# A change to a kernel

A Trainium2 kernel in Tile. Each change is traced through the code before it is run; then its result is given, and at the end why.

## The inputs

From the reference program:

~~~python
D_MODEL = 2048
BATCH = 1
SEQ = 1024
DEPTH = 1
DEC_BATCH = 8
DEC_SEQ = 1
PAST_LEN = 4096
PAGE_SIZE = 128
ATT_HEADS = 8
ATT_KV_HEADS = 2
ATT_HEAD_DIM = 128
ATT_WIDTH = ATT_HEADS * ATT_HEAD_DIM
ATT_KV_WIDTH = ATT_KV_HEADS * ATT_HEAD_DIM
ATT_SCALE = ATT_HEAD_DIM ** -0.5
IDX_HEADS = 16
IDX_DIM = 64
IDX_SCALE = (IDX_HEADS * IDX_DIM) ** -0.5
TOPK_MAX = 256
Q_BLOCK = 128
ML_HEADS = 4
ML_QK_DIM = 128
ML_V_DIM = 256
ML_WIDTH = ML_HEADS * ML_V_DIM
ML_CHUNK = 64
MIX_WIDTH = ATT_WIDTH + ML_WIDTH
RMS_EPS = 1e-6
IN_SIZES = (ATT_WIDTH, ATT_KV_WIDTH, ATT_KV_WIDTH, IDX_HEADS * IDX_DIM, IDX_DIM, IDX_HEADS, ATT_WIDTH,
            ML_HEADS * ML_QK_DIM, ML_HEADS * ML_QK_DIM, ML_WIDTH, ML_HEADS, ML_HEADS, ML_WIDTH, ML_WIDTH)
IN_WIDTH = sum(IN_SIZES)
kernel_name = "hymba_dsa_mlstm_decoder_step"
_drawn_inputs = setup_inputs
def setup_inputs(seed: int = 0) -> dict:
    key = jax.random.key(seed)
    ks = jax.random.split(key, 20)
    n_pages = PAST_LEN // PAGE_SIZE
    used = DEC_BATCH * n_pages
    n_pool = used + max(1, used // 4)
    f32 = jnp.float32
    page_table = jax.random.permutation(ks[0], n_pool)[:used].reshape(DEC_BATCH, n_pages).astype(jnp.int32)
    return {
        'x_prompt': jax.random.normal(ks[1], (BATCH, SEQ, D_MODEL), f32),
        'x_sample': jax.random.normal(ks[2], (DEC_BATCH, DEC_SEQ, D_MODEL), f32),
        'cache_k': jax.random.normal(ks[3], (DEPTH, n_pool, PAGE_SIZE, ATT_KV_HEADS, ATT_HEAD_DIM), f32),
        'cache_v': jax.random.normal(ks[4], (DEPTH, n_pool, PAGE_SIZE, ATT_KV_HEADS, ATT_HEAD_DIM), f32),
        'cache_idx_k': jax.random.normal(ks[5], (DEPTH, n_pool, PAGE_SIZE, IDX_DIM), f32),
        'state_C': 0.1 * jax.random.normal(ks[6], (DEPTH, DEC_BATCH, ML_HEADS, ML_V_DIM, ML_QK_DIM), f32),
        'state_n': 0.5 * jax.random.normal(ks[7], (DEPTH, DEC_BATCH, ML_HEADS, ML_QK_DIM), f32),
        'state_m': jax.random.normal(ks[8], (DEPTH, DEC_BATCH, ML_HEADS), f32),
        'page_table': page_table,
        'norm_w': 1.0 + 0.01 * jax.random.normal(ks[9], (DEPTH, D_MODEL), f32),
        'w_in': jax.random.normal(ks[10], (DEPTH, D_MODEL, IN_WIDTH), f32) * D_MODEL ** -0.5,
        'b_igate': 0.1 * jax.random.normal(ks[11], (DEPTH, ML_HEADS), f32),
        'b_fgate': 3.0 + 0.1 * jax.random.normal(ks[12], (DEPTH, ML_HEADS), f32),
        'ml_norm_w': 1.0 + 0.01 * jax.random.normal(ks[13], (DEPTH, ML_WIDTH), f32),
        'w_out': jax.random.normal(ks[14], (DEPTH, MIX_WIDTH, D_MODEL), f32) * MIX_WIDTH ** -0.5,
        'final_norm_w': 1.0 + 0.01 * jax.random.normal(ks[15], (D_MODEL,), f32),
    }
def setup_inputs(seed=0):
    import zlib
    import numpy as np
    out = dict(_drawn_inputs(seed))
    spreads = {}
    factors = {'norm_w': 3.364,
     'ml_norm_w': 200.0,
     'final_norm_w': 161.337,
     'b_igate': 2.965,
     'cache_k': 3.484,
     'cache_v': 3.563,
     'cache_idx_k': 3.615}
    for name, (base, spread) in spreads.items():
        noise = np.random.default_rng([zlib.crc32(name.encode()), seed]).standard_normal(out[name].shape)
        drawn = base * np.exp(spread * noise) if base else spread * noise
        out[name] = __import__('jax').numpy.asarray(drawn.astype(out[name].dtype))
    for name, factor in factors.items():
        out[name] = (out[name] * factor).astype(out[name].dtype)
    return out
~~~

## The kernel

This version passes the check below. Parts that the changes do not touch are left out, as marked.

~~~python
from contextlib import ExitStack
import numpy as np
import concourse.bass as bass
import concourse.tile as tile
from concourse import bacc, mybir
F32 = mybir.dt.float32
F32R = mybir.dt.float32r
BF16 = mybir.dt.bfloat16
I32 = mybir.dt.int32
AF = mybir.ActivationFunctionType
OP = mybir.AluOpType
AX = mybir.AxisListType
PSUM = bass.MemoryType.PSUM
D = 2048
S = 1024
NB = 8
# ... lines 17 to 36 left out
T_MV = 9
T_AK = 17
T_AV = 19
T_AQ = 21
T_MQ = 29
T_MK = 33
T_G = 37
T_AZ = 53
NT = 61
T_PRE = 58
# ... lines 47 to 81 left out
class Job:
    def __init__(self, name, start, end, weight, gen, *conds):
        self.name, self.start, self.end, self.weight, self.gen, self.conds = name, start, end, weight, gen, conds
class Lane:
# ... lines 86 to 89 left out
        self.done = set()
# ... lines 91 to 108 left out
    def step(self, now, amount=1.0):
        self.now = now
        self.debt -= amount
        while self.debt < 0:
            if self.cur is None and not self._ready():
                self.debt = 0.0
                return
            self.debt += self._next()
    def ensure(self, name):
        while name not in self.done:
            assert self.cur is not None or self.jobs, name
            self._next()
def body(tc, A, stop=None):
    nc = tc.nc
    V, SC, G, PE, SY = nc.vector, nc.scalar, nc.gpsimd, nc.tensor, nc.sync
    ctx = ExitStack()
    fix = ctx.enter_context(tc.tile_pool(name="fix", bufs=1))
    psj = ctx.enter_context(tc.tile_pool(name="psj", bufs=1, space=PSUM))
    psg = ctx.enter_context(tc.tile_pool(name="psg", bufs=5, space=PSUM))
    wst = ctx.enter_context(tc.tile_pool(name="wst", bufs=3))
# ... lines 129 to 135 left out
    def spin(n):
        p = psg.tile([128, 512], F32, name="bank")
        for _ in range(n):
            PE.matmul(p[:, :256], cmask[:, :128], cmask, start=True, stop=True)
    onesf = fix.tile([128, 128], F32, name="onesf")
    V.memset(onesf, 1.0)
    early = ExitStack()
    ear = early.enter_context(tc.tile_pool(name="ear", bufs=1, side="right"))
# ... lines 144 to 148 left out
    idxs = ear.tile([128, NB, 2], I32, name="idxs")
# ... lines 150 to 154 left out
    dec = fix.tile([128, T_G, NB], F32, name="dec")
    rstd = fix.tile([128, R], F32, name="rstd")
    pin = tc.keep_in_program_order
# ... lines 158 to 175 left out
    def wload(src, cols, pool, raws, bufs, tag=""):
# ... lines 177 to 179 left out
        def load(s, queue=SY):
            return queue.dma_start(raw[:, s, :cols], src[:, s])
# ... lines 182 to 185 left out
    def wsplit(src, cols, pool, raws, bufs, tie=False, tag=""):
        H, L, load, cast = wload(src, cols, pool, raws, bufs, tag)
# ... lines 188 to 192 left out
    evctx = ExitStack()
    evp = evctx.enter_context(tc.tile_pool(name="evp", bufs=6))
    xctx = ExitStack()
    xp = xctx.enter_context(tc.tile_pool(name="xp", bufs=1))
    xH = [xp.tile([128, R], F32R, name=f"xH{k}") for k in range(KT)]
    xL = [xp.tile([128, R], F32R, name=f"xL{k}") for k in range(KT)]
    def row_rstd(accs, out, n, r, tie=False):
        m = (n + 127) // 128
        p = bank()
        for c in range(m):
            w = min(128, n - c * 128)
            for x, acc in enumerate(accs):
                m1 = PE.matmul(p[:w, c:c + 1], acc[:, c * 128:c * 128 + w], onesf[:, 0:1],
# ... lines 206 to 214 left out
        G.tensor_tensor(r[:, :m], r[:, :m], mhalf.to_broadcast([128, m]), OP.pow)
        yield
        for c4 in range(0, m, 4):
            p = bank()
            n4 = min(512, n - c4 * 128)
            for c in range(c4, min(m, c4 + 4)):
                w = min(128, n - c * 128)
                m1 = PE.transpose(p[:, (c - c4) * 128:(c - c4) * 128 + w], r[:w, c:c + 1].to_broadcast([w, 128]),
# ... lines 223 to 227 left out
    x0ctx = ExitStack()
    x0 = x0ctx.enter_context(tc.tile_pool(name="x0", bufs=3))
# ... lines 230 to 234 left out
    def xbegin():
# ... lines 236 to 241 left out
        for _, _, load, _ in ws:
# ... lines 243 to 246 left out
        for _, _, load, _ in ws:
# ... lines 248 to 279 left out
    def chunks(t):
        return CHQ if T_IQ <= t < T_MV else CH
    def load_norms(t):
        j = t - T_AZ
        out = []
        for c0, cn in CH:
            cp = min(cn, S - c0)
            rb = evp.tile([128, CN], F32, name="ev")
            SY.dma_start(rb[:, :cp], rcS[j // 4][j % 4, c0:c0 + cp].partition_broadcast(128))
            out.append(rb)
        return out
    def evac(t, ps, cols, pool=None, norms=None):
# ... lines 292 to 294 left out
        for c, (c0, cn) in enumerate(chs):
            if full is not None:
                e = full[:cols, c0:c0 + cn]
            elif t < T_MV:
# ... lines 299 to 301 left out
            if T_MK <= t < T_G:
# ... lines 303 to 306 left out
            if t < T_G and c + 1 == len(chs):
                G.tensor_copy(dec[:cols, t, :], e[:, cp:cn])
            if t == T_MISC:
                pass
            elif t < T_MV:
# ... lines 312 to 316 left out
                for z in range(2):
                    for x, hl in enumerate((H, L)):
# ... lines 319 to 327 left out
            elif t < T_AQ:
# ... lines 329 to 331 left out
            elif t < T_MQ:
                j = t - T_AQ
                SY.dma_start(aqS[j // 4][(j % 4) * 128:(j % 4 + 1) * 128, c0:c0 + cp], e[:, :cp])
            elif t < T_G:
                j = t - T_MQ
# ... lines 337 to 349 left out
            elif t < T_AZ and (t - T_G) % 2 == 0:
                j = 8 + (t - T_G) // 2
# ... lines 352 to 354 left out
            elif t < T_AZ:
                j = 8 + (t - T_G) // 2
# ... lines 357 to 361 left out
                G.tensor_tensor(e, sg, e, OP.mult)
                G.tensor_tensor(s2, s2, e, OP.mult)
                SY.dma_start(gateS[j * 128:(j + 1) * 128, c0:c0 + cn], s2)
            else:
                late.append((c0, cn, cp, e))
        for c, (c0, cn, cp, e) in enumerate(late):
# ... lines 368 to 374 left out
            G.tensor_tensor(e, e, rb, OP.mult)
# ... lines 376 to 387 left out
    def index_weights(ev):
        for b4 in range(2):
            p = bank().rearrange("p (a b) -> p a b", a=4)
            for j in range(4):
                c0 = (b4 * 4 + j) * 128
                PE.transpose(p[:, j, :NMISC], ev[:NMISC, c0:c0 + 128], ident[:NMISC, :NMISC])
# ... lines 394 to 397 left out
    def job_index(groups):
        with tc.tile_pool(name="ix", bufs=2) as px:
# ... lines 400 to 415 left out
            for blocks in groups:
                n = len(blocks)
                Sv = []
                for i in blocks:
                    W = (i + 1) * 128
                    s = px.tile([128, S], F32, name="s")
                    Sv.append(s)
                    for h in range(16):
                        qi = qis[nq]
                        for c0, cn in cuts(W):
                            p = bank()
                            for x in range(2):
                                PE.matmul(p[:, :cn], qi[:, h % 4, :], ki[x][:, c0:c0 + cn], start=(x == 0), stop=(x == 1))
# ... lines 429 to 456 left out
                for q, i in enumerate(blocks):
# ... lines 458 to 462 left out
                for q, i in enumerate(blocks):
# ... lines 464 to 467 left out
                    tops.append(px.tile([128, S], BF16, name="qi", bufs=2))
# ... lines 469 to 471 left out
                for bit in range(30, -1, -1):
                    pin(V.tensor_scalar(cand, Tt, 1 << bit, None, OP.bitwise_or))
                    W0, W1 = ((i + 1) * 128 for i in blocks)
                    src = tops if bit >= 16 else Sv
                    V.tensor_scalar(junk2[:, :W1], src[1][:, :W1], cand[:, 1:2].bitcast(F32), None, OP.is_ge)
                    SC.activation(junk2[:, :W1], junk2[:, :W1], AF.Copy, accum_out=cnt[:, 1:2])
                    if bit >= 16:
                        V.tensor_scalar(junk[:, :W0], src[0][:, :W0], cand[:, 0:1].bitcast(F32), None, OP.is_ge)
                        SC.activation(junk[:, :W0], junk[:, :W0], AF.Copy, accum_out=cnt[:, 0:1])
                    else:
                        V.tensor_scalar(junk[:, :W0], src[0][:, :W0], cand[:, 0:1].bitcast(F32), None,
# ... lines 483 to 486 left out
                del tops, src
# ... lines 488 to 490 left out
                for q, i in enumerate(blocks):
# ... lines 492 to 506 left out
    def job_att():
        vctx.close()
        early.close()
        blocks = [(0, i) for i in range(7, -1, -1)] + [(1, i) for i in range(8)]
        pairs = [(g, i, hp) for g, i in blocks for hp in range(2)]
        with tc.tile_pool(name="at", bufs=2) as pa:
# ... lines 513 to 520 left out
            def load_v(g):
                vt = []
                for x in range(2):
                    vt.append(pa.tile([128, 512], F32, name="pP", bufs=6))
                    SY.dma_start(vt[x], avS[g][:, x * 512:x * 512 + 512])
                return vt
            def split_v(vt):
                vH, vL = (pa.tile([128, 8, 128], F32R, name=f"v{x}", bufs=1) for x in "HL")
                for b4 in range(2):
                    p = bank().rearrange("p (a b) -> p a b", a=4)
                    for j in range(4):
                        PE.transpose(p[:, j, :], vt[b4][:, j * 128:j * 128 + 128], ident)
# ... lines 533 to 552 left out
            def scores(pair, x, S2):
# ... lines 554 to 560 left out
                for hh in range(2):
# ... lines 562 to 564 left out
                    for z, (a_, b_) in enumerate(((qH, kH), (qH, kL), (qL, kH))):
                        PE.matmul(p[:, :cn], a_[:, h, :], b_[:, c0:c0 + cn], start=(z == 0), stop=(z == 2))
# ... lines 567 to 569 left out
                    S2["P"][hh].append(P)
            def soft(pair, S2):
                g, i, hp = pair
                cs = cuts((i + 1) * 128)
                for hh in range(2):
# ... lines 575 to 578 left out
                    for x, (c0, cn) in enumerate(cs):
# ... lines 580 to 584 left out
            def start():
                return {"st": [pa.tile([128, 6], F32, name="st", bufs=4) for _ in range(2)], "P": [[], []]}
            def groups(pair):
# ... lines 588 to 590 left out
                n0 = sum((k2 + kn) * 128 <= cs[0][1] for k2, kn in gs)
                return gs[:n0], gs[n0:]
            def values(pair, S2, gs):
# ... lines 594 to 597 left out
                for k2, kn in gs:
                    pt = bank()
                    for kk in range(kn):
                        c0 = (k2 + kk) * 128
                        x = int(c0 >= cs[0][1])
                        for hh in range(2):
                            PE.transpose(pt[:, kk * 256 + hh * 128:kk * 256 + hh * 128 + 128],
# ... lines 605 to 609 left out
                    for kk in range(kn):
                        ks_ = slice(kk * 256, kk * 256 + 256)
                        for z, (a_, b_) in enumerate(((vH, pH), (vH, pL), (vL, pH))):
                            PE.matmul(oT[:, :256], a_[:, k2 + kk, :], b_[:, ks_],
                                      start=(k2 + kk == 0 and z == 0), stop=(k2 + kk == i and z == 2))
            cost = [1.0 + (i + 1) * 0.5 for _, i, _ in pairs]
# ... lines 616 to 622 stand in the diff
            now = start()
            scores(pairs[0], 0, now)
            scores(pairs[0], 1, now)
            soft(pairs[0], now)
            yield 2
            for n, pair in enumerate(pairs):
# ... lines 629 to 655 left out
                if nxt is None or nxt[0] != g:
                    p = bank()
                    PE.transpose(p[:32, :128], cur["rc"].rearrange("p h i -> p (h i)"), ident)
# ... lines 659 to 668 left out
    def job_gates():
        gT = fix.tile([128, 3, 32], F32, name="gT")
        mlc["gT"] = gT
        with tc.tile_pool(name="gt", bufs=1) as pg:
# ... lines 673 to 699 left out
            for x in range(2):
                PE.transpose(pe[:1, x * 32:x * 32 + 32], e2[:, x:x + 1], ident[:32, :32])
# ... lines 702 to 711 left out
            PE.transpose(pc[:32, 0:1], mm[:, 0].rearrange("p h c -> p (h c)"), ident[:1, :1])
# ... lines 713 to 726 left out
            for x, src in enumerate((g, t2, b)):
                PE.transpose(p[:, x, :32], src, ident[:32, :32])
            V.tensor_copy(gT, p[:, 0:3, :32])
            yield 500
    def job_ml():
        gT = mlc["gT"]
        with tc.tile_pool(name="ml", bufs=2) as pm:
# ... lines 734 to 745 left out
            def load(c, h0):
# ... lines 747 to 750 left out
                SY.dma_start(rb.rearrange("p x h t -> p (x h t)"),
                             rowS[c, h0 // 2].rearrange("x h t -> (x h t)").partition_broadcast(128))
# ... lines 753 to 765 left out
            def prep(c, h0, qk, vT, dk, d, qt):
                pS = bank().rearrange("p (a b) -> p a b", a=4)
                for hh in range(2):
                    PE.matmul(pS[:, hh, :], qk[:, 2 + hh, :], qk[:, hh, :], start=True, stop=True)
                for hh in range(2):
                    PE.transpose(pS[:, 2 + hh, :], qk[:, 2 + hh, :], ident)
                if c < NT0 // 128:
                    pv = vT.rearrange("p (h x) t -> p h (x t)", h=2)
                else:
                    pv = bank().rearrange("p (a b) -> p a b", a=2)
                    for x in range(4):
                        PE.transpose(pv[:, x // 2, (x % 2) * 128:(x % 2) * 128 + 128], vT[:, x, :], ident)
# ... lines 778 to 785 left out
                G.tensor_copy(aH[:, :, 256:258], onec)
                G.tensor_scalar(aL[:, :, 256:258], onec, 0.0, None, OP.mult)
                return c, h0, dk, qt, ((dH, aH), (dH, aL), (dL, aH)), ((kH, aH), (kH, aL), (kL, aH))
            def main(c, h0, dk, qt, dv, kv):
                nds = []
                for hh in range(2):
                    h = h0 + hh
                    nd = bank()[:, :258]
                    if c:
                        PE.matmul(nd, qt[:, hh, :], C[:, h, :], start=True, stop=False)
                    for z, (l, r) in enumerate(dv):
                        PE.matmul(nd, l[:, hh, :], r[:, hh, :], start=(c == 0 and z == 0), stop=(z == 2))
                    nds.append(nd)
                    cu = bank()[:, :258]
                    for z, (l, r) in enumerate(kv):
                        PE.matmul(cu, l[:, hh, :], r[:, hh, :], start=(z == 0), stop=(z == 2))
# ... lines 802 to 816 left out
                G.tensor_scalar(st[:, 3], st[:, 2], 1.0 / 256, EPS, OP.mult, OP.add)
                G.tensor_tensor(st[:, 4], st[:, 3], mhalf.to_broadcast([128, 2]), OP.pow)
                G.tensor_tensor(st[:, 5], st[:, 4], st[:, 1], OP.mult)
                hms = []
                for hh in range(2):
                    hms.append(pm.tile([128, 256], F32, name="hm"))
                    V.tensor_scalar(hms[hh], nds[hh][:, :256], st[:, 5, hh:hh + 1], None, OP.mult)
                return c, h0, hms
            def tail(c, h0, hms):
                tsl = slice(c * 128, (c + 1) * 128)
                pH = bank().rearrange("p (a b) -> p a b", a=4)
                for hh in range(2):
                    for x in range(2):
                        PE.transpose(pH[:, hh * 2 + x, :], hms[hh][:, x * 128:x * 128 + 128], ident)
# ... lines 831 to 835 left out
            for _ in range(5):
# ... lines 837 to 840 left out
            ld.append(load(*steps[2]))
# ... lines 842 to 844 left out
            for n in range(len(steps)):
# ... lines 846 to 848 left out
                if n + 3 < len(steps):
                    ld.append(load(*steps[n + 3]))
# ... lines 851 to 853 left out
                    if n + 2 < len(steps):
                        dcs = [decay(*ld.pop(0))]
                    yield 1
            tail(*mid)
# ... lines 858 to 874 stand in the diff
            iqs = pd.tile([64, 16, NB], F32, name="iqs", bufs=1)
            g8 = pd.tile([128, 8], F32, name="g8", bufs=1)
            SY.dma_start(g8, A["cst"][:, C_G8:C_G8 + 8])
# ... lines 878 to 884 left out
            SY.dma_start(wib, miscS[64:80, S:R].partition_broadcast(128))
# ... lines 886 to 890 left out
            def fetch(m):
                if m < NB * 4:
                    kp = pd.tile([128, 4, 128], F32, name="kp", bufs=3)
                    pin(G.indirect_dma_start(out=kp.rearrange("p r k -> p (r k)"), out_offset=None, in_=A["cik"],
                                             in_offset=bass.IndirectOffsetOnAxis(ap=idx[:, m:m + 1], axis=0)))
                    kps.append(kp)
# ... lines 897 to 900 left out
            for b in range(NB):
                ps = bank()
                for c in range(4):
# ... lines 904 to 911 left out
                    for r in range(4):
                        PE.matmul(ps[:, c * 128:c * 128 + 128], kp[:, r, :], bd[:, r].rearrange("p g h -> p (g h)"),
# ... lines 914 to 919 left out
            for b in range(NB):
                PE.matmul(pn[0:1, b * 16:b * 16 + 16], dec[0:64, T_MISC, b:b + 1], iqs[:, :, b], start=True, stop=True)
# ... lines 922 to 926 left out
    def job_dsel():
        NP1 = NPG + 1
        with tc.tile_pool(name="dq", bufs=1, side="right") as pd:
            sp = pd.tile([128, NB, NP1], F32, name="sp")
            pti = pd.tile([128, NB * NPG], I32, name="pti")
            SY.dma_start(pti, A["pt"].partition_broadcast(128))
# ... lines 933 to 941 left out
            def total(src):
                with nc.allow_low_precision("counts"):
                    V.tensor_reduce(cb, src, AX.X, OP.add)
                p = bank()
                PE.matmul(p[:, :NB], onesb, cb, start=True, stop=True)
# ... lines 947 to 971 left out
            def ranks(m):
                mf = m.rearrange("p b g -> p (b g)")
                p1 = bank()
                PE.matmul(p1[:, :NB * NP1], trib, mf, start=True, stop=True)
                p2 = bank()
                PE.matmul(p2[:, :NB * NP1], onesb, mf, start=True, stop=True)
# ... lines 978 to 999 left out
            pti2 = pd.tile([128, 2, 256], I32, name="ri")
            ptf = pd.tile([128, 2, 256], BF16, name="ptf")
            V.tensor_scalar(pti2[:, 0], pti[:, 0:256], 4, None, OP.arith_shift_right)
            V.tensor_scalar(pti2[:, 1], pti[:, 0:256], 15, None, OP.bitwise_and)
            V.tensor_copy(ptf, pti2)
            yield 5000
            i16 = cst[:, C_I16:C_I16 + 16].unsqueeze(1).to_broadcast([128, 16, 16])
            ph = bank()
            for b in range(NB):
                for u in range(2):
                    ug = slice(u * 16, u * 16 + 16)
                    oa = pd.tile([128, 16, 16], BF16, name="oa", bufs=1)
# ... lines 1012 to 1019 left out
                                        ptf[:, x, c0:c0 + 16].unsqueeze(2).to_broadcast([128, 16, 16]), OP.mult)
                    V.tensor_scalar(ob[:, :, 0], ob[:, :, 0], cst[:, C_PIX:C_PIX + 1], None, OP.mult)
                    for g in range(16):
# ... lines 1023 to 1028 stand in the diff
            V.tensor_copy(rb, pv[:, :, 2, :])
            V.scalar_tensor_tensor(ra, pv[:, :, 1, :], 16.0, rb, OP.mult, OP.add)
            V.tensor_copy(rb, pv[:, :, 0, :])
            V.scalar_tensor_tensor(ra, ra, 128.0, rb, OP.mult, OP.add)
# ... lines 1033 to 1035 left out
            SY.dma_start(idxs, slotS.rearrange("b (u p) -> p b u", p=128), allow_slow_non_contiguous=True)
            yield 2000
    def job_dml():
        with tc.tile_pool(name="dm", bufs=1, side="right") as pd:
            gi = pd.tile([128, 2, 4, NB], F32, name="gi")
            SY.dma_start(gi[:, 0], miscS[80:84, S:R].partition_broadcast(128))
            SY.dma_start(gi[:, 1], miscS[84:88, S:R].partition_broadcast(128))
            bb = pd.tile([128, 2, 4], F32, name="bb")
            SY.dma_start(bb, A["bg"].partition_broadcast(128))
# ... lines 1045 to 1047 left out
            SY.dma_start(m0, A["sm"].partition_broadcast(128))
            for _ in range(4):
                yield 2000
            pin(V.tensor_tensor(gi, gi, bb.unsqueeze(3).to_broadcast([128, 2, 4, NB]), OP.add))
            ig, lf = gi[:, 0], gi[:, 1]
# ... lines 1053 to 1066 left out
            mq = dec[:, T_MQ:T_MQ + 4, :]
            mk = dec[:, T_MK:T_MK + 4, :]
# ... lines 1069 to 1073 left out
            for _ in range(3):
                yield 2000
            pn = bank()
            PE.matmul(pn[:, :32], onesf, qn.rearrange("p h b -> p (h b)"), start=True, stop=True)
# ... lines 1078 to 1082 left out
            with tc.tile_pool(name="dv", bufs=1, side="right") as pr:
                rows(pr, lambda j: kw[:, j] if j < 4 else mq[:, j - 4], krowS)
            yield 6000
            ho = pd.tile([128, 4, 2, NB], F32, name="ho")
            with tc.tile_pool(name="dc", bufs=2, side="right") as pc:
                def fetch(b, u):
                    bc = pc.tile([128, 2, 2, 128], F32, name="bc")
                    for x in range(2):
                        SY.dma_start(bc[:, x].rearrange("p a b -> p (a b)"),
                                     krowS[b, x * 512 + u * 256:x * 512 + u * 256 + 256].partition_broadcast(128))
# ... lines 1093 to 1096 left out
                for b in range(NB):
                    for u in range(2):
# ... lines 1099 to 1101 left out
                        for y in range(2):
                            h = u * 2 + y
                            pin(SC.activation(Cb[:, y], Cb[:, y], AF.Copy, scale=aa[:, h, b:b + 1]))
                            for x in range(2):
                                V.scalar_tensor_tensor(Cb[:, y, x], bc[:, 0, y], dec[:, T_MV + h * 2 + x, b:b + 1],
# ... lines 1107 to 1117 left out
            pq = bank()
            PE.matmul(pq[:, :64], onesf, h2.rearrange("p a b c -> p (a b c)"), start=True, stop=True)
            qv = pq[:, :64].rearrange("p (h x b) -> p h x b", h=4, x=2)
            V.tensor_copy(t1, qv[:, :, 0])
            V.tensor_tensor(t1, qv[:, :, 1], t1, OP.add)
            V.tensor_scalar(t1, t1, 1.0 / 256, EPS, OP.mult, OP.add)
            G.tensor_tensor(t1, t1, mhalf.unsqueeze(2).to_broadcast([128, 4, NB]), OP.pow)
# ... lines 1125 to 1130 stand in the diff
            c64 = pd.tile([64, 2, 64], F32, name="c64")
            cc = pd.tile([64, 2], F32, name="cc")
            for x in range(2):
                V.tensor_tensor(c64[:, x].rearrange("p (b h) -> p b h", h=8),
                                cntp[0:64, x].unsqueeze(2).to_broadcast([64, NB, 8]),
                                ident[0:64, 0:64].rearrange("p (b h) -> p b h", h=8), OP.mult)
            V.tensor_reduce(cc, c64, AX.X, OP.add)
            bias = pd.tile([64, 256], F32, name="bias")
            SY.dma_start(bias, A["cst"][:64, C_I256:C_I256 + 256])
# ... lines 1140 to 1172 stand in the diff
                    v = V.tensor_tensor(jk.rearrange("p (v h) d -> p v h d", v=2),
                                    kg[u].rearrange("p (v d) -> p v d", v=2).unsqueeze(2).to_broadcast([128, 2, 4, 128]),
                                    qb.rearrange("p (v h) d -> p v h d", v=2), OP.mult)
                    pin(v)
                    V.tensor_reduce(lT[:, u, b * 8:b * 8 + 8], jk, AX.X, OP.add)
                V.tensor_tensor(kn[:, b, :].rearrange("p (v h) -> p v h", v=2),
# ... lines 1179 to 1185 stand in the diff
            pn = bank()
            PE.matmul(pn[:64, 0:1], kn.rearrange("p b h -> p (b h)"), onesf[:, 0:1], start=True, stop=True)
            st = pd.tile([64, 8], F32, name="st")
            P = pd.tile([64, 256], F32, name="P")
# ... lines 1190 to 1202 left out
            p3 = bank()
            for u in range(2):
                PE.transpose(p3[:, u * 64:u * 64 + 64], P[:, u * 128:u * 128 + 128], ident[:64, :64])
            PE.matmul(p3[:, 128:192], pb, ident[:64, :64], start=True, stop=True)
# ... lines 1207 to 1223 stand in the diff
                                PT[:, 2, b * 8:b * 8 + 8].rearrange("p (v h) -> p v h", v=2),
                                dec[:, T_AV:T_AV + 2, b].unsqueeze(2).to_broadcast([128, 2, 4]), OP.mult)
            V.tensor_tensor(ot, po[:, :64].rearrange("p (b h) -> p h b", b=NB), kn.rearrange("p b h -> p h b"), OP.add)
# ... lines 1227 to 1232 stand in the diff
        return "att" in lanes[0].done
    def ix_free():
        return "index" in lanes[0].done
    def ix_weight(blocks):
        w = [(i + 1) * 128 for i in blocks]
        return (sum(16 * (x * 1.53 + 100) + 7.0 * x for x in w) + 6000 + 15 * (w[0] * 0.3 + w[1] * 0.3 + 900)
                + 16 * (w[0] * 1.3 + w[1] * 0.95 + 850))
# ... lines 1240 to 1251 stand in the diff
    pb0 = None
    def mixload(ci, k, pool, tie=False):
        c0, cn = CB[ci]
        h = pool.tile([128, cn], F32R, name=f"mH{k}", bufs=1)
# ... lines 1256 to 1259 left out
        src = attS[k // 4][(k % 4) * 128:(k % 4 + 1) * 128] if k < 8 else hS[(k - 8) * 128:(k - 7) * 128]
        SY.dma_start(h.bitcast(F32), src[:, c0:c0 + cn])
# ... lines 1262 to 1275 left out
    def wsrc(t, q):
        return A["wm"][q] if t == 0 else A["wa"][t - 1 if t < T_MV else t - 9, q]
    def mm(ps, cols, t, q, c, H, L, between={}):
        c0, cn = chunks(t)[c]
        for k in range(4):
# ... lines 1281 to 1284 left out
            for w_, x_, z in ((H, xH, 0), (H, xL, 1), (L, xH, 2)):
                m = PE.matmul(ps[:cols, :cn], w_[:, k, :cols], x_[kk][:, c0:c0 + cn],
# ... lines 1287 to 1289 left out
    def proj(ts, hook=None):
        pss = []
        for x, t in enumerate(ts):
            nc_ = len(chunks(t))
            if x:
                pss.append([bank() for c in range(nc_)])
            else:
                pss.append([psj.tile([128, 512], F32, name=f"pj{(t * nc_ + c) % 3}") for c in range(nc_)])
        for q in range(4):
            ws = []
            for x, t in enumerate(ts):
                cols = NMISC if t == 0 else 128
                with tc.high_priority():
# ... lines 1303 to 1306 left out
                    elif x:
                        ws.append(wsplit(wsrc(t, q), cols, x0, 2, 4, True))
                    else:
                        ws.append(wsplit(wsrc(t, q), cols, wst, 2, 3))
# ... lines 1311 to 1316 stand in the diff
                for c in range(len(pss[x])):
# ... lines 1318 to 1325 stand in the diff
            for k in pend[:2]:
                mids.append(mixload(0, pend.pop(0), pb0, True))
        return pss
    vctx = ExitStack()
    def vproj():
        pv = vctx.enter_context(tc.tile_pool(name="pv", bufs=1))
        c0, cn = CB[0]
        now = 4.0 * T_MV
        parts = (((0, 1, 2), (0,)), ((3, 4), (1, 2, 3)))
        spans = [len(bs) * 512 + len(js) * cn for bs, js in parts]
        for g in range(2):
            for (bs, js), span in zip(parts, spans):
                ps = [bank() if x is None else psj.tile([128, 512], F32, name=f"pj{x}")
                      for x in (None, 0, 1, 2, None)[:len(bs) + len(js)]]
                for n in range(KT):
# ... lines 1341 to 1347 left out
                    for p, b in zip(ps, bs):
                        for z, (w_, x_) in enumerate(prods):
                            PE.matmul(p, x_[:, b * 128:b * 128 + 128], w_.rearrange("p a b -> p (a b)"),
                                      start=(n == 0 and z == 0), stop=(n == KT - 1 and z == 2))
                    for p, j in zip(ps[len(bs):], js):
                        for z, (w_, x_) in enumerate(prods):
                            PE.matmul(p[:, :cn], w_[:, j, :], x_[:, c0:R],
                                      start=(n == 0 and z == 0), stop=(n == KT - 1 and z == 2))
                    amount = 16.0 * span / (sum(spans) * KT)
                    for lane in lanes:
                        lane.step(now, amount)
                    now += amount
                with tc.high_priority():
# ... lines 1361 to 1366 left out
                    for p, j in zip(ps[len(bs):], js):
                        for t0, t1 in ((c0, c0 + 256), (c0 + 256, R)):
                            e = evp.tile([128, CN], F32, name="ev")
                            V.tensor_tensor(e[:, :t1 - t0], p[:, t0 - c0:t1 - c0], rstd[:, t0:t1], OP.mult)
                            if t1 == R:
                                G.tensor_copy(dec[:, T_MV + g * 4 + j, :], e[:, S - t0:R - t0])
# ... lines 1373 to 1377 left out
    def xhook(q, ws):
        if q:
            ws.append(wsplit(wsrc(0, q), NMISC, wst, 2, 3, True))
# ... lines 1381 to 1392 left out
    pss = proj((0, 1, 2), xhook)
    with tc.high_priority():
        for _ in norm:
            pass
    x0ctx.close()
    with tc.tile_pool(name="mp", bufs=1) as mp, tc.tile_pool(name="iqp", bufs=1) as iqp:
        with tc.high_priority():
            misc = evac(0, pss[0], NMISC, mp)
        with tc.high_priority():
            for t in (1, 2):
                evac(t, pss[t], 128, iqp)
        for t in range(3, T_MV):
            pss = proj((t,))
            with tc.high_priority():
                evac(t, pss[0], 128, iqp)
# ... lines 1408 to 1410 left out
    for t in range(T_AK, NT):
        if t == T_AZ:
            lanes[0].ensure("att")
        norms = load_norms(t) if t >= T_AZ else None
        pss = proj((t,))
        if t == T_PRE:
            lanes[0].ensure("ml")
            lanes[1].ensure("dml")
            pb0 = mctx.enter_context(tc.tile_pool(name="pb0", bufs=1, side="right"))
        with tc.high_priority():
            evac(t, pss[0], 128, None, norms)
        if t == T_PRE:
# ... lines 1423 to 1425 left out
    xctx.close()
    evctx.close()
    korder = PRE + tuple(k for k in range(KT) if k not in PRE)
    tm = ctx.enter_context(tc.tile_pool(name="tm", bufs=1))
    yctx = ExitStack()
    pb = yctx.enter_context(tc.tile_pool(name="pb", bufs=2))
    pm = mctx.enter_context(tc.tile_pool(name="pm", bufs=2, side="right"))
    def finish(ys, accs):
# ... lines 1434 to 1438 left out
        for _ in rr:
# ... lines 1440 to 1450 left out
    for t in range(KT):
        p = bank()[:, :cn]
        n = 0
        for q in range(4):
# ... lines 1455 to 1457 left out
            for k in range(4):
                mH, mL = mixb[0][korder[q * 4 + k]]
                for w_, x_ in ((H, mH), (H, mL), (L, mH)):
                    PE.matmul(p, w_[:, k, :], x_, start=(n == 0), stop=(n == 47))
# ... lines 1462 to 1466 left out
        ys.append(y)
        sq = pb.tile([128, cn], F32, name="sq")
        SC.activation(sq if t else acc, y, AF.Square)
        if 0 < t < KT - 1:
            G.tensor_tensor(acc, acc, sq, OP.add)
        if mids:
            mixmake(*mids.pop(0), True, pb)
        if 1 <= t <= len(PRE):
            mids.append(mixload(1, korder[t - 1], tm, True))
    todo = finish(ys, (acc, sq))
    mctx.close()
    NBK = NT0 // 128
    pt = ctx.enter_context(tc.tile_pool(name="pt", bufs=1, side="right"))
    ss = pt.tile([128, NBK, 8], F32, name="ss")
    yt = [[None] * 4 for _ in range(NBK)]
    def wslice(g, n):
        return A["wt"][g, n].rearrange("p (a b) -> p a b", a=4)
    def resid(g):
# ... lines 1485 to 1488 left out
        SY.dma_start(f, A["fnr"][g * 512:g * 512 + 512].partition_broadcast(128))
        return f
    def block(p, b, n, H, L):
        mH, mL = mixb[1][korder[n]]
        bs = slice(b * 128, b * 128 + 128)
        for x_, w_, z in ((mH, H, 0), (mL, H, 1), (mH, L, 2)):
            PE.matmul(p, x_[:, bs], w_.rearrange("p a b -> p (a b)"), start=(n == 0 and z == 0),
                      stop=(n == KT - 1 and z == 2))
    def close(g, b, p, f):
        y = yt[b][g]
        V.tensor_tensor(y, p, y, OP.add)
        jk = pt.tile([128, 512], BF16, name="jk")
        SC.activation(jk, y, AF.Square, accum_out=ss[:, b, g:g + 1])
        if g < 3:
            G.tensor_tensor(y, y, f, OP.mult)
        if g == 2:
            V.tensor_tensor(ss[:, b, 4:5], ss[:, b, 0:1], ss[:, b, 1:2], OP.add)
            V.tensor_tensor(ss[:, b, 4:5], ss[:, b, 4:5], ss[:, b, 2:3], OP.add)
            V.tensor_scalar(ss[:, b, 4:5], ss[:, b, 4:5], 1.0 / D, EPS, OP.mult, OP.add)
        if g == 3:
            V.tensor_scalar(ss[:, b, 5:6], ss[:, b, 3:4], 1.0 / D, ss[:, b, 4:5], OP.mult, OP.add)
            G.tensor_tensor(ss[:, b, 6:7], ss[:, b, 5:6], mhalf, OP.pow)
            rs = ss[:, b, 6:7]
            SC.activation(yt[b][0], yt[b][0], AF.Copy, scale=rs)
            SY.dma_start(A["yP"][b, :, 0:512], yt[b][0])
            V.scalar_tensor_tensor(y, y, rs, f, OP.mult, OP.mult)
            SY.dma_start(A["yP"][b, :, 1536:2048], y)
            SC.activation(yt[b][1], yt[b][1], AF.Copy, scale=rs)
            SC.dma_start(A["yP"][b, :, 512:1024], yt[b][1])
            V.tensor_scalar(yt[b][2], yt[b][2], rs, None, OP.mult)
            SY.dma_start(A["yP"][b, :, 1024:1536], yt[b][2])
    homes = ((0, 1, 2, None, None), (None, 0, 1, None, None), (2, None, None, 0, 1), (None,) * 5)
    pw = None
    for g in range(4):
        ps = [bank() if x is None else psj.tile([128, 512], F32, name=f"pj{x}") for x in homes[g]]
        ws = []
        for n in range(KT):
# ... lines 1526 to 1532 left out
            ws.append((H, L))
            for b in range(NBK if g < 3 else 2):
                block(ps[b], b, n, H, L)
            if not g:
                if n < 4:
                    mids.append(mixload(1, korder[len(PRE) + n], pt, True))
# ... lines 1539 to 1542 left out
        if not g:
            for _ in todo:
                pass
            yctx.close()
            pw = ctx.enter_context(tc.tile_pool(name="pw", bufs=1))
        for b in range(NBK):
            if g == 3 and b > 1:
                for n, (H, L) in enumerate(ws):
                    block(ps[b], b, n, H, L)
            with tc.high_priority():
                close(g, b, ps[b], f)
    ctx.close()
def layout(x_prompt, x_sample, cache_k, cache_v, cache_idx_k, state_C, state_n, state_m, page_table,
# ... lines 1556 to 1565 left out
    korder = PRE + tuple(k for k in range(KT) if k not in PRE)
# ... lines 1567 to 1576 left out
    a["ck"] = npa(cache_k)[0].reshape(POOL * 128, 256)
    a["cv"] = npa(cache_v)[0].reshape(POOL * 128, 256)
# ... lines 1579 to 1583 left out
    a["pte"] = np.repeat(pt.reshape(32, 8).T, 16, axis=0)
# ... lines 1585 to 1603 left out
    A = {}
    for name, a in arrays.items():
        A[name] = nc.dram_tensor(f"in_{name}_dram", a.shape, mybir.dt.from_np(a.dtype), kind="ExternalInput").ap()
    for name, shape in OUTS.items():
        A[name] = nc.dram_tensor(f"out_{name}_dram", shape, F32, kind="ExternalOutput").ap()
# ... lines 1609 to 1617 left out
~~~

## The check

Each version is built for the chip and then run in the instruction-level simulator with its race detector on. The run must end, and the outputs must be finite and agree with the reference within bounds. A version can fail by a data race, a semaphore race, a deadlock, NaN or inf, wrong values, a read of memory that it has not written, or a refusal by the build. The simulator fills memory that was never written with NaN and refuses most reads of bytes that still belong to an earlier tile. Tile gives a tile its slot at its first write; tiles of one tag take their slots in the order in which the code first writes them, while other ready work may be reordered; a deadlock over slots is found when the kernel is built.

## Change 1, to the kernel above

~~~diff
--- before.py
+++ after.py
@@ -616,7 +616,7 @@
             load_k(0)
             vt = load_v(0)
             pre = load_q(*blocks[0])
-            yield 4
+            yield 8
             split_v(vt)
             split_q(*pre)
             pre = load_q(*blocks[1])
@@ -858,17 +858,18 @@
             for h in range(4):
                 SY.dma_start(A["C_p"][h], C[:, h, :256])
                 SY.dma_start(A["n_p"][h].rearrange("(p o) -> p o", o=1), C[:, h, 256:257])
+    fine = set()
     slotS = tc.dram_tile([NB, 256], I32, name="slotS")
     krowS = dt_([NB, 1024], "krowS")
     qrowS = dt_([NB, 1024], "qrowS")
     def rows(pool, col, dst):
-        vr = pool.tile([NB, 8, 128], F32, name="vr")
         for x in range(2):
+            vr = pool.tile([NB, 4, 128], F32, name="vr")
             p = bank().rearrange("p (a b) -> p a b", a=4)
             for y in range(4):
                 PE.transpose(p[:NB, y, :], col(x * 4 + y), ident)
-            V.tensor_copy(vr[:, x * 4:x * 4 + 4], p[:NB])
-        SY.dma_start(dst, vr.rearrange("p a b -> p (a b)"))
+            V.tensor_copy(vr, p[:NB])
+            SY.dma_start(dst[:, x * 512:x * 512 + 512], vr.rearrange("p a b -> p (a b)"))
     def job_dscore():
         with tc.tile_pool(name="ds", bufs=2, side="right") as pd:
             iqr = pd.tile([128, 4, 16, NB], F32, name="iqr", bufs=1)
@@ -1023,6 +1024,10 @@
                         PE.matmul(ph[:16, b * 48:(b + 1) * 48], oa[:, g, :], ob[:, g].rearrange("p a b -> p (a b)"),
                                   start=(u == 0 and g == 0), stop=(u == 1 and g == 15))
                     yield 2800
+                if b == 5:
+                    with tc.tile_pool(name="dr", bufs=1, side="right") as pq:
+                        rows(pq, lambda j: dec[:, T_AQ + j, :], qrowS)
+                    yield 1000
             pv = ph[:16, :NB * 48].rearrange("p (b x l) -> p b x l", b=NB, x=3)
             ra = pd.tile([16, NB, 16], F32, name="ra")
             rb = pd.tile([16, NB, 16], F32, name="rb")
@@ -1125,6 +1130,27 @@
             V.tensor_tensor(hh, hh, t1.unsqueeze(2).to_broadcast([128, 4, 2, NB]), OP.mult)
             SY.dma_start(hS[:, S:R].rearrange("(a p) b -> p a b", p=128), hh.rearrange("p h x b -> p (h x) b"))
             yield 3000
+    dctx = ExitStack()
+    first = []
+    def gather(src, b, pool, bufs):
+        out = []
+        for u in range(2):
+            g = pool.tile([128, 256], F32, name="kv", bufs=bufs)
+            gi = G.indirect_dma_start(out=g, out_offset=None, in_=A[src],
+                                      in_offset=bass.IndirectOffsetOnAxis(ap=idxs[:, b, u:u + 1], axis=0))
+            out.append(g)
+            if not u:
+                pin(gi)
+        return out
+    def qload(b, pool, bufs):
+        qb = pool.tile([128, 8, 128], F32, name="qb", bufs=bufs)
+        SY.dma_start(qb.rearrange("p a b -> p (a b)"), qrowS[b].partition_broadcast(128))
+        return qb
+    def job_dfirst():
+        dp = dctx.enter_context(tc.tile_pool(name="dp", bufs=1, side="right"))
+        for b in range(2):
+            first.append((qload(b, dp, 2), gather("ck", b, dp, 4)))
+        yield 1
     def job_datt():
         with tc.tile_pool(name="da", bufs=1, side="right") as pd:
             kn = pd.tile([128, NB, 8], F32, name="kn")
@@ -1140,33 +1166,17 @@
             bn = pd.tile([64, 1], F32, name="bn")
             V.tensor_scalar(bn, cc[:, 1:2], -1.0, POS, OP.add, OP.mult)
             lT = pd.tile([128, 2, 64], F32, name="lT")
-            def gather(src, b):
-                out = []
-                for u in range(2):
-                    g = pd.tile([128, 256], F32, name="kv", bufs=6)
-                    gi = G.indirect_dma_start(out=g, out_offset=None, in_=A[src],
-                                         in_offset=bass.IndirectOffsetOnAxis(ap=idxs[:, b, u:u + 1], axis=0))
-                    out.append(g)
-                    if not u:
-                        pin(gi)
-                return out
-            def qload(b):
-                qb = pd.tile([128, 8, 128], F32, name="qb", bufs=3)
-                SY.dma_start(qb.rearrange("p a b -> p (a b)"), qrowS[b].partition_broadcast(128))
-                return qb
-            kgs = [gather("ck", b) for b in range(2)]
-            with tc.tile_pool(name="dq", bufs=1, side="right") as pq:
-                rows(pq, lambda j: dec[:, T_AQ + j, :], qrowS)
-            qbs = [qload(b) for b in range(2)]
-            yield 2500
-            yield 2500
+            kgs = [k for _, k in first]
+            qbs = [q for q, _ in first]
+            vgs = []
             yield 2500
             V.tensor_scalar(bias, bias, cc[:, 0:1], NEG, OP.is_ge, OP.mult)
             for b in range(NB):
                 if b + 2 < NB:
-                    kgs.append(gather("ck", b + 2))
-                if b + 2 < NB:
-                    qbs.append(qload(b + 2))
+                    kgs.append(gather("ck", b + 2, pd, 10))
+                    qbs.append(qload(b + 2, pd, 3))
+                else:
+                    vgs.append(gather("cv", b + 2 - NB, pd, 10))
                 qb, kg = qbs.pop(0), kgs.pop(0)
                 for u in range(2):
                     jk = pd.tile([128, 8, 128], F32, name="jk", bufs=1)
@@ -1179,7 +1189,7 @@
                                 dec[:, T_AQ:T_AQ + 8, b].rearrange("p (v h) -> p v h", v=2),
                                 dec[:, T_AK:T_AK + 2, b].unsqueeze(2).to_broadcast([128, 2, 4]), OP.mult)
                 yield 5000
-            vgs = [gather("cv", b) for b in range(2)]
+            vgs += [gather("cv", b, pd, 10) for b in range(2, 4)]
             p2 = bank()
             for u in range(2):
                 PE.transpose(p2[:64, u * 128:u * 128 + 128], lT[:, u, :], ident)
@@ -1207,17 +1217,21 @@
             PT = pd.tile([128, 3, 64], F32, name="PT")
             V.tensor_copy(PT, p3[:, :192].rearrange("p (a b) -> p a b", a=3))
             yield 4000
+            fine.add(1)
             po = bank()
             for b in range(NB):
-                if b + 2 < NB:
-                    vgs.append(gather("cv", b + 2))
+                if b + 4 < NB:
+                    vgs.append(gather("cv", b + 4, pd, 10))
                 vg = vgs.pop(0)
                 for v in range(2):
                     o = b * 8 + v * 4
                     for u in range(2):
-                        PE.matmul(po[:, o:o + 4], vg[u][:, v * 128:v * 128 + 128], PT[:, u, o:o + 4],
-                                  start=(u == 0), stop=(u == 1))
-                yield 2500
+                        m = PE.matmul(po[:, o:o + 4], vg[u][:, v * 128:v * 128 + 128], PT[:, u, o:o + 4],
+                                      start=(u == 0), stop=(u == 1))
+                        if not v and not u:
+                            pin(m)
+                yield 3000
+            fine.discard(1)
             ot = pd.tile([128, 8, NB], F32, name="ot")
             for b in range(NB):
                 V.tensor_tensor(kn[:, b, :].rearrange("p (v h) -> p v h", v=2),
@@ -1227,6 +1241,7 @@
             for x in range(2):
                 SY.dma_start(attS[x][:, S:R].rearrange("(a p) b -> p a b", p=128), ot[:, x * 4:x * 4 + 4])
             yield 3000
+        dctx.close()
     def att_free():
         return "datt" in lanes[1].done
     def dml_free():
@@ -1240,12 +1255,13 @@
     groups = ((2, 3), (4, 5), (6, 7))
     lanes = [Lane([Job("gates", T_MV, T_MV + 1.5, 8500, job_gates),
                    Job("index", T_MV, 35.5, 3000 + sum(map(ix_weight, groups)), lambda: job_index(groups)),
-                   Job("att", T_MQ, 47.75, 2 * 2 * sum(2 * (1 + (i + 1) * 0.5) for i in range(8)) + 6, job_att, att_free),
+                   Job("att", T_MQ, 47.75, 2 * 2 * sum(2 * (1 + (i + 1) * 0.5) for i in range(8)) + 10, job_att, att_free),
                    Job("ml", T_G + 11.25, T_PRE, 38, job_ml)]),
              Lane([Job("dscore", T_MV, 18, 16 + 128 + 2, job_dscore),
-                   Job("dsel", T_MV, 34, 2000 + 31 * 1700 + 10000 + 16 * 2800 + 2000, job_dsel),
-                   Job("datt", T_MQ, 38.5, 7500 + 8 * 5000 + 4000 + 8 * 2500 + 3000, job_datt, ix_free),
-                   Job("dml", T_G + 11.25, T_PRE - 0.5, 20000 + 16 * 2500 + 5000, job_dml, dml_free)])]
+                   Job("dsel", T_MV, 34, 2000 + 31 * 1700 + 11000 + 16 * 2800 + 2000, job_dsel),
+                   Job("dfirst", T_MK, 34.5, 1, job_dfirst),
+                   Job("datt", T_MQ, 38.5, 2500 + 8 * 5000 + 4000 + 8 * 3000 + 3000, job_datt, ix_free),
+                   Job("dml", T_G + 11, T_PRE - 0.5, 20000 + 16 * 2500 + 5000, job_dml, dml_free)])]
     gateV = gateS.rearrange("(k p) r -> k p r", p=128)
     mixb = [[None] * KT for _ in CB]
     mctx = ExitStack()
@@ -1311,6 +1327,7 @@
             if hook:
                 with tc.high_priority():
                     xloads(q)
+            done = set()
             for x, t in enumerate(ts):
                 cols = NMISC if t == 0 else 128
                 H, L = ws[x]
@@ -1318,8 +1335,12 @@
                     step = lambda: next(norm, None)
                     between = {(2, 0): {0: step}, (2, 1): {0: step, 2: step}}.get((x, c)) if hook and q == 3 else None
                     mm(pss[x][c], cols, t, q, c, H, L, between or {})
-            for lane in lanes:
-                lane.step(ts[0] * 4 + q)
+                    for y in tuple(fine):
+                        done.add(y)
+                        lanes[y].step(ts[0] * 4 + q, 1.0 / len(pss[x]))
+            for y, lane in enumerate(lanes):
+                if y not in fine and y not in done:
+                    lane.step(ts[0] * 4 + q)
             if len(mids) > 3 or mids and not pend:
                 for _ in range(2):
                     mixmake(*mids.pop(0), True)
~~~

### Trace

1. The hunks in order.
 - `job_att`: `yield 4` becomes `yield 8`.
 - `fine = set()` is new. `rows` now allocates `vr` as [8, 4, 128] twice, with two DMAs into halves of `dst`.
 - `job_dsel`: at `b == 5`, `rows` runs into `qrowS` from a pool "dr", then `yield 1000`.
 - `gather` and `qload` move out and take a pool and a buffer count. `job_dfirst` opens "dp" (qb 2, kv 4) in `dctx`.
 - `job_datt`: uses `first`; kv has 10 slots and qb 3 in "da"; V gathers start at b = 6.
 - P·V loop: prefetch depth 4, one matmul in four pinned, `yield 3000`, `fine` set and cleared. `dctx.close()` follows.
 - Job table: weights and times. `proj`: lanes in `fine` step once per chunk.

2. `rows`. For x=0 the transposes write `p[:8, 0..3, :]` with columns 0..3. The copy fills all of `vr` and the DMA writes `dst[:, 0:512]`. For x=1 it is columns 4..7 and `dst[:, 512:1024]`. Copy shapes are both [8, 4, 128], and the DMA sides are both [8, 512]. Both callers use `bufs=1` pools, so the second `vr` takes the slot of the first. Its first write must wait for the first DMA, which is earlier in the code, so no cycle forms. VectorE reads PSUM and writes SBUF, which is legal. The dml reader takes `krowS[b, x * 512 + u * 256 : ... + 256]`, and every range lies inside a written half.

3. Is `dec[:, 21..28, :]` written when `rows` now reads it inside dsel? The writer is `G.tensor_copy(dec[:cols, t, :], ...)` in `evac(t)`, traced in t order, complete after t = 28. Total dsel weight is 2000 + 52700 + 11000 + 44800 + 2000 = 112500. After the b = 5 rows there remain 1000 + 4·2800 + 2000 = 14200, about 13 %. The job follows dscore (end 18) and ends at 34, so `rows` comes near 34 − 0.126·16 = 32. The pacing lines of `Lane` are left out, but reaching this point before 29 would need dsel to run about three tiles early over sixteen. The printed weights give no such lead. The read comes after the writes.

4. Does `rows` disturb `ph`? `ph` is an open bank with column groups `b*48`. The insertion is after both u of b = 5, so group 5 has had `stop` and group 6 has not started. `rows` takes other banks through `bank()`. The Trainium skill's PSUM page says a start clears bits of the bank it writes only, so `ph` is untouched. Slots: psg has 5, `ph` holds one, and each `p` in `rows` is freed by its own copy before any yield. That closes.

5. Pools on the right side. Order: "ear" at the bottom, "dq" (with "dr" nested and closed before its yield) closed at the end of dsel, then "dp", then "da". "da" closes with its `with`, then `dctx.close()` runs, then the generator ends and datt enters `done`. `early.close()` is in `job_att`, whose condition is `"datt" in lanes[1].done`. `idxs`, in "ear", thus outlives all gathers. dml opens "dm" only once `"att" in lanes[0].done`. Stack order holds.

6. `job_dfirst`: `qload(0)`, K0, `qload(1)`, K1. `qrowS` was written at b = 5 of dsel, and `idxs` by the last DMA of dsel; both are earlier in the same lane. qb takes 2 tiles in 2 slots, kv 4 in 4, so nothing is reused. Does anything free "dp" before the reads at b = 0, 1? Only `dctx.close()` does, after datt.

7. kv in "da", 10 slots. b=0..4 write K2..K6, ten tiles. b=5 writes K7 over K2, read at b=2. b=6: V0 over K3, read at b=3. b=7: V1 over K4. After the loop V2 and V3 take K5 and K6, read at 5 and 6. P·V: b=0 has V4 over K7, read at b=7; b=1 has V5 over V0, read at P·V b=0; b=2 has V6 over V1; b=3 has V7 over V2. Each freeing reader precedes its writer in the code. Could live Python names such as `kg` hold a slot? In the passing version with 6 slots, at b=1 `kg`, `kgs` and the new pair were 8 live tiles, so holding by name would already have stopped it. No deadlock.

8. Indices. `kgs` starts [K0, K1] and `qbs` [Q0, Q1]. At b both append b+2, then pop b. At b=6 `b + 2 - NB` is 0, at 7 it is 1, then 2 and 3, then `b + 4` for b = 0..3 gives 4..7. `vgs.pop(0)` at b yields Vb, eight in all. qb 3 slots: Q5 at b=3 reuses Q2, read at b=2. Values are in order.

9. The pinned matmul. `pin(m)` is on v=0, u=0. Its inputs are Vb's first gather, itself pinned earlier, and PT, so for its inputs it cannot wait on anything behind it. `po` has sixteen column groups in one bank. Might a v=1 start come between v=0's u=0 and u=1 and clear its bits? The code order is u=0, u=1 per v, and the new pins add no edge against that order. Prefetch of four pairs makes a late `vg[1]` less likely than with two. The printed lines do not show whether the builder orders disjoint groups of a bank, so a small risk stays.

10. `fine`. `po = bank()` stays in the running generator, so steps between chunks insert PE work and V gathers between `mm` calls. The chunk accumulations sit in "psj" banks, distinct from `po`, so interleaved starts do not touch them. With three chunks the amounts are 3 · 1/3 = 1. A lane cleared midway is in `done` and gets no second step. `fine` first set in the trailing loop takes effect at the next q. `done` in `proj` is a local, not the lane's attribute.

11. Weights. att: 8 + 2 = 10. datt yields printed are 2500, 8·5000, 4000, 8·3000, 3000, matching its sum. dsel gains 1000 and its `yield 1000`. dfirst is 1 with `yield 1`. No late ensure depends on more.

12. Space. "dp" is 2·4 + 4·1 = 12 KiB and kv grows by 4 KiB, while the removed inner "dq" held 4 KiB of `vr`. The datt peak grows by 12 KiB, at a time when `ix_free` has the "ix" pool closed. In the "ix" period, 12 KiB of "dp" replaces the closed "dq". "dr" adds 2 KiB. The full total cannot be formed, as most tiles are left out; this is the remaining build risk.

13. Weighing: no certain fault found. The riskiest new access is the early read of `dec[:, T_AQ + j, :]` in dsel, closed by the `evac` writes ending at t = 28 against about t = 32. Residual risks are space first, then the group order in `po`. The forecast is that the version passes.

Verdict before the run: it passes the check (chance of passing: 82 in 100).

### Result

The version passed the check.

## Why change 1 passed

A near version produced NaN or inf:

~~~text
NonfiniteError: bank_7085 has 2048 nan elements, 50%
~~~

From that version to this one:

~~~diff
--- before.py
+++ after.py
@@ -1005,7 +1005,4 @@
             V.tensor_copy(ptf, pti2)
             yield 5000
-            with tc.tile_pool(name="dr", bufs=1, side="right") as pq:
-                rows(pq, lambda j: dec[:, T_AQ + j, :], qrowS)
-            yield 1000
             i16 = cst[:, C_I16:C_I16 + 16].unsqueeze(1).to_broadcast([128, 16, 16])
             ph = bank()
@@ -1028,4 +1025,8 @@
                                   start=(u == 0 and g == 0), stop=(u == 1 and g == 15))
                     yield 2800
+                if b == 5:
+                    with tc.tile_pool(name="dr", bufs=1, side="right") as pq:
+                        rows(pq, lambda j: dec[:, T_AQ + j, :], qrowS)
+                    yield 1000
             pv = ph[:16, :NB * 48].rearrange("p (b x l) -> p b x l", b=NB, x=3)
             ra = pd.tile([16, NB, 16], F32, name="ra")
~~~

The place most exposed is the moved read `dec[:, T_AQ + j, :]` in `rows`, which covers tiles 21 to 28. `evac(t)` writes them with `G.tensor_copy(dec[:cols, t, :], ...)` as t advances, so the read must be traced after `evac(28)`. The line `if b == 5:` keeps it there: after it 1000 + 4·2800 + 2000 = 14200 of 112500 remain, which on even pacing from 18 to 34 is near tile 32.

The near version called `rows` before `ph = bank()`, with 1000 + 16·2800 + 2000 = 47800 remaining, near tile 27.2. There `proj` of 27 is still running, so columns 27 and 28 are unwritten. The second bank of `rows` holds four transposes (j = 4 to 7) of 8·128 = 1024 elements each. Tiles 27 and 28 are j = 6 and 7, giving 2·1024 = 2048 of 4096, the 50% of the message. The message does not name the tile, so the pair is likely, but count and timing agree.

The rule comes from the checker: memory never written holds NaN. Tile orders a read only after writes that the code has already traced. `datt`, which held `rows` before the change, starts at `T_MQ`, 29.

On a chip. No chip run of this version is shown, and a pass in the simulator leaves that open.

The trace in hindsight. The forecast was right. Step 3 decided it: it named the writer, the last tile needed (28) and the time of the read, and its 14200 of 112500 recounts correctly. The near version's NaN fits the same estimate. Step 3 rested on the left-out pacing of `Lane`, step 9 on unseen builder behaviour for groups in `po`, step 12 on a total that cannot be formed. The pass settles in the checker the space doubt and the values in `po`. It also bears out that the slots of `kv` in step 7 give no deadlock.

To carry over. When a job that a pacing lane interleaves with the projections gets an earlier read of a shared tile, compute from the remaining yield weight which projection is then being traced, and compare it with the last `evac` that writes the columns read.
